# A change to a kernel

A Trainium2 kernel in raw Bass. Each change is traced through the code before it is run; then its result is given, and at the end why.

## The inputs

From the reference program:

~~~python
D_MODEL = 2048
BATCH = 1
SEQ = 256
DEPTH = 1
CONV_CH = 1024
CONV_K = 31
N_HEADS = 8
QK_NOPE = 128
QK_ROPE = 64
V_HEAD = 128
QK_HEAD = QK_NOPE + QK_ROPE
Q_LORA = 768
KV_LORA = 512
ATTN_CH = N_HEADS * V_HEAD
MIX_WIDTH = CONV_CH + ATTN_CH
IN_COLS = 2 * CONV_CH + Q_LORA + KV_LORA + QK_ROPE
ROPE_THETA = 10000.0
Q_BLOCK = 128
D_FF = ((8 * D_MODEL // 3 + 255) // 256) * 256
EPS = 1e-6
MIX_WIDTH_2 = D_MODEL
HEAD_DIM = 128
ATTN_WIDTH = MIX_WIDTH_2 // 2
ATTN_HEADS = ATTN_WIDTH // HEAD_DIM
KV_HEADS = 2
GQA_GROUP = ATTN_HEADS // KV_HEADS
WINDOW = 128
ATTN_BLOCK = 128
GLA_WIDTH = MIX_WIDTH_2 - ATTN_WIDTH
GLA_HEADS = 4
GLA_KEY_WIDTH = GLA_WIDTH // 2
GLA_DK = GLA_KEY_WIDTH // GLA_HEADS
GLA_DV = GLA_WIDTH // GLA_HEADS
GLA_DECAY_RANK = 16
GLA_GATE_NORMALIZER = 16.0
GLA_CHUNK = 64
D_FF_2 = 5632
CONV_WIDTH = 3
NORM_EPS = 1e-6
IN_TOTAL = sum(IN_WIDTHS)
_drawn_inputs = setup_inputs
def setup_inputs(seed=0):
    out = dict(first_inputs(seed))
    for name, value in second_inputs(seed + 1).items():
        if name != "x":
            out[name + "_2"] = value
    return out
def setup_inputs(seed=0):
    import zlib
    import numpy as np
    out = dict(_drawn_inputs(seed))
    spreads = {}
    factors = {'conv_ln_b': 3.958,
     'norm1_g_2': 5.277,
     'attn_q_norm_g_2': 8.0,
     'attn_k_norm_g_2': 8.0,
     'attn_sink_2': 8.0,
     'gla_ba_fwd_2': 7.547,
     'gla_ba_bwd_2': 7.451,
     'gla_out_norm_g_2': 8.0,
     'norm2_g_2': 5.915,
     'conv_b_2': 6.333}
    for name, (base, spread) in spreads.items():
        noise = np.random.default_rng([zlib.crc32(name.encode()), seed]).standard_normal(out[name].shape)
        drawn = base * np.exp(spread * noise) if base else spread * noise
        out[name] = __import__('jax').numpy.asarray(drawn.astype(out[name].dtype))
    for name, factor in factors.items():
        out[name] = (out[name] * factor).astype(out[name].dtype)
    return out
~~~

## The kernel

This version passes the check below. Parts that the changes do not touch are left out, as marked.

~~~python
from contextlib import ExitStack
import numpy as np
import concourse.bass as bass
from concourse import mybir
F32 = mybir.dt.float32
F32R = mybir.dt.float32r
I32 = mybir.dt.int32
ALU = mybir.AluOpType
ACT = mybir.ActivationFunctionType
X = mybir.AxisListType.X
P = 128
SEQ = 256
# ... lines 13 to 15 left out
NB = 512
EPS = 1e-6
RING = 4
# ... lines 19 to 33 left out
DFF = 5632
FC = DFF // P
FB = DFF // NB
# ... lines 37 to 39 left out
GH, DK, DV, RANK, CHUNK = 4, 128, 256, 16, 64
# ... lines 41 to 54 left out
SHAPES = []
def _phase(blocks, tiles, width):
    start = len(SHAPES)
    SHAPES.extend([(kc, width(b)) for b in range(blocks) for kc in tiles])
# ... lines 59 to 71 left out
T_FF1 = _phase(2 * FB, [2] * 8, lambda b: NB)
# ... lines 73 to 78 left out
T_FF2 = _phase(2 * FB, [2] * 8, lambda b: NB)
# ... lines 80 to 84 left out
SUM_AT = {(0, 6): 0, (0, 8): 1, (0, 11): 2, (0, 14): 3, (0, 16): 4,
          (1, 6): 5, (1, 8): 6, (1, 10): 7, (1, 13): 8, (1, 15): 9, (1, 18): 10, (2, 12): 11}
SUM_PAIRS = [7, 10, 13, 15, 17] + [7, 9, 12, 14, 16, 3, 18]
SUMS1 = len(SEVEN[0])
def seven_count(q, p):
    return sum(len(SEVEN[i]) for i in range(q)) + sum(i < p for i in SEVEN[q])
def sum_index(q, p):
    return SUM_PAIRS.index(p) if q == 0 else SUM_PAIRS.index(p, SUMS1)
def dn_tile(q, p, b):
# ... lines 94 to 99 stand in the diff
F_XT1, F_LAT, F_MIX1, F_XT2, F_FF1 = 0, 8, 13, 21, 29
F_XT3 = F_FF1
F_MIX2, F_XT4 = F_XT3 + 8, F_XT3 + 16
def tp_bank(F):
    return 4 + (F + (2 if F >= F_XT3 else 0)) % 4
GAINS = [("pre_mix_norm", KD), ("q_norm", QC), ("kv_norm", KVC), ("conv_b", CC), ("conv_ln_g", CC),
         ("conv_ln_b", CC), ("conv_out_norm", CC), ("attn_out_norm", CC), ("pre_ffn_norm", KD),
         ("norm1_g_2", KD), ("norm2_g_2", KD)]
# ... lines 108 to 113 left out
def build(nc, a, out):
    ctx = ExitStack()
    with ctx:
# ... lines 117 to 123 left out
        def sem(name):
            return ctx.enter_context(nc.semaphore(name))
# ... lines 126 to 130 left out
        raw = sb("raw", [P, RING, 2, NB])
        w_hi = sb("w_hi", [P, RING, 2, NB], F32R)
        w_lo = sb("w_lo", [P, RING, 2, NB], F32R)
# ... lines 134 to 202 left out
        prod_s = stage[:, 1].rearrange("p c s -> p (c s)").rearrange("p (t n) -> p t n", t=TOK)
        raw_s = gate_s
        prod_T = stage[:, 2]
        cg, cval = stage[:, 1], stage[:, 2]
        a_s = attn1[:, :, 0:NB]
        sg_s = attn1[:, :, NB:2 * NB]
        kpe = attn1[:, :, 0:3 * ROPE]
        pos = kpeT[:, 0, 0:TOK].bitcast(I32)
# ... lines 211 to 216 stand in the diff
            sem("params_landed"), sem("late_landed"), sem("grow_landed"), sem("out_landed"))
        rows_landed = sem("rows_landed")
        ident_ready, consts_ready, masks_ready = sem("ident_ready"), sem("consts_ready"), sem("masks_ready")
        rows_T, gains_ready = sem("rows_T"), sem("gains_ready")
        dve_step, act_step, pool_step = sem("dve_step"), sem("act_step"), sem("pool_step")
        ms_ready, rstd_ready, sq_done = sem("ms_ready"), sem("rstd_ready"), sem("sq_done")
        u_ready, cu_ready, cu_free = sem("u_ready"), sem("cu_ready"), sem("cu_free")
        conv_first, conv_tap = sem("conv_first"), sem("conv_tap")
        trig_arg, trig_abs, trig_done = sem("trig_arg"), sem("trig_abs"), sem("trig_done")
        at_T, at_qk, at_S, at_max, at_exp, at_PT, at_pT, at_PV, at_out = (
            sem("at_T"), sem("at_qk"), sem("at_S"), sem("at_max"), sem("at_exp"), sem("at_PT"), sem("at_pT"),
            sem("at_PV"), sem("at_out"))
        rope_ready, kpe_ready = sem("rope_ready"), sem("kpe_ready")
        qpe_half, qpe_T, qpe_copied = sem("qpe_half"), sem("qpe_T"), sem("qpe_copied")
        ln_mm, ln_dve, ln_act = sem("ln_mm"), sem("ln_dve"), sem("ln_act")
        mix_conv, conv_hi, y_ready = sem("mix_conv"), sem("conv_hi"), sem("y_ready")
        conv_silu, ln_centre, ln_square = sem("conv_silu"), sem("ln_centre"), sem("ln_square")
        first_hi, first_chunk = sem("first_hi"), sem("first_chunk")
        first_half, row_sq0 = sem("first_half"), sem("row_sq0")
        row_sq, row_y, x_new = sem("row_sq"), sem("row_y"), sem("x_new")
        ct_center, ct_free, cg_silu, prod_ready, aT_hi_ready, aT_ready, conv2_step = (
            sem("ct_center"), sem("ct_free"), sem("cg_silu"), sem("prod_ready"),
            sem("aT_hi_ready"), sem("aT_ready"), sem("conv2_step"))
        gate_turned, value_turned = sem("gate_turned"), sem("value_turned")
        comb_ready, comb_hi, comb_split, comb_used = sem("comb_ready"), sem("comb_hi"), sem("comb_split"), sem("comb_used")
        sums_ready, sums_hi, sums_split = sem("sums_ready"), sem("sums_hi"), sem("sums_split")
        ff_sums_ready, ff_sums_hi, ff_sums_split = sem("ff_sums_ready"), sem("ff_sums_hi"), sem("ff_sums_split")
        ff_ready, ff_hi, ff_split, ff_used = sem("ff_ready"), sem("ff_hi"), sem("ff_split"), sem("ff_used")
        ff_copied, ff_step, ff_added, ff_value = sem("ff_copied"), sem("ff_step"), sem("ff_added"), sem("ff_value")
        first_copied, extra_free, extra_in = sem("first_copied"), sem("extra_free"), sem("extra_in")
        turned, turn_rounded, turn_split = sem("turned"), sem("turn_rounded"), sem("turn_split")
        gl_mm, gl_act, gl_dve = sem("gl_mm"), sem("gl_act"), sem("gl_dve")
        fac_diff, fac_exp, fac_ready = sem("fac_diff"), sem("fac_exp"), sem("fac_ready")
        g_AT, g_at, g_KT, g_kt, g_SS, g_st, g_O, g_o = (
            sem("g_AT"), sem("g_at"), sem("g_KT"), sem("g_kt"), sem("g_SS"), sem("g_st"), sem("g_O"), sem("g_o"))
        mix2_ready, gate2_ready = sem("mix2_ready"), sem("gate2_ready")
        qk_normed, at_sum, half_added = sem("qk_normed"), sem("at_sum"), sem("half_added")
# ... lines 254 to 260 left out
        def a_sum(k, i):
            hi, lo = sum_slot(k)
            return hi[:, i, :], lo[:, i, :]
# ... lines 264 to 271 left out
        w_in2, w_out2, w_up2, w_down2 = (chunks(a["w_in_2"]), chunks(a["w_out_2"]), chunks(a["w_up_2"]),
                                         chunks(a["w_down_2"]))
        def landed(c0, step):
            turn = c0 // RING + 1
            return 16 * (turn + min(turn, 8 * GATES // RING)) + (16 // RING) * step
        def cols(n, w=NB):
            return bass.ts(n, w)
        def in_sbuf(eng, B, base=0):
            eng.wait_ge(gemm_free[B % 2], base + B // 2 + 1)
# ... lines 281 to 294 left out
        def _(sp):
            x_in = a["x"][0].rearrange("(t p) n -> p t n", p=P)
            def gain_loads(lo, hi):
                n = sum(k for _, k in GAINS[1:lo])
                for name, k in GAINS[lo:hi]:
                    sp.dma_start(rows[n:n + k, 0, :], a[name].rearrange("o (c p) -> (o c) p", p=P)).then_inc(params_landed, 16)
                    n += k
            def conv_loads():
                taps = a["conv_w"][0].rearrange("k (c p) -> (k c) p", p=P)
                sp.dma_start(rows[:, 1, :], taps[0:P, :]).then_inc(params_landed, 16)
                sp.dma_start(rows[0:TAPS * CC - P, 2, :], taps[P:TAPS * CC, :]).then_inc(params_landed, 16)
# ... lines 306 to 308 left out
                sp.dma_start(rows[0:2 * FC, 6, :], a["conv_b_2"].rearrange("o (c p) -> (o c) p", p=P)).then_inc(params_landed, 16)
            def other_loads():
                sp.dma_start(invf[:], a["inv_freq"].to_broadcast([P, 96])).then_inc(params_landed, 16)
                sp.dma_start(pos, a["positions"].rearrange("o (t p) -> p (o t)", p=P),
                             allow_slow_non_contiguous=True).then_inc(params_landed, 16)
                sp.dma_start(sinkb[:], a["attn_sink_2"].to_broadcast([P, HEADS])).then_inc(params_landed, 16)
            def load(c0, step, w, k0, at):
                kc, width = SHAPES[c0]
                s = c0 % RING
                if c0 >= RING:
                    sp.wait_ge(lo_ready, c0 - RING + 1 + step)
                sp.dma_start(raw[:, s, :kc, :width], w[:, k0:k0 + kc, at]).then_inc(raw_landed[s], 16)
            def load_block(c0, step, w, tiles, at):
                k0 = 0
                for n, kc in enumerate(tiles):
                    load(c0 + n, step, w, k0, at)
                    k0 += kc
            def load_gate(b, n):
                c0 = T_IN1 + 8 * b + n
                s = c0 % RING
                if c0 >= RING:
                    sp.wait_ge(lo_ready, c0 - RING + 1)
                for i in range(2):
                    at = i * CONV + b * GW
                    sp.dma_start(raw[:, s, :, cols(i, GW)], w_in[:, 2 * n:2 * n + 2, at:at + GW]).then_inc(raw_landed[s], 16)
            for n in range(2):
                sp.dma_start(x_sb[:, :, cols(n, GW)], x_in[:, :, cols(n, GW)]).then_inc(x_landed[n], 16)
                load_gate(0, n)
            for n in range(1, 4):
                sp.dma_start(x_sb[:, :, cols(n)], x_in[:, :, cols(n)]).then_inc(x_landed[n + 1], 16)
# ... lines 339 to 351 left out
            for b in range(3):
                load_block(T_IN1 + 8 * (GATES + b), 0, w_in, [2] * 8, slice(2 * CONV + b * LATW, 2 * CONV + (b + 1) * LATW))
            for b in range(3):
                load_block(T_UQ + 3 * b, 0, w_uq, [2] * 3, cols(b))
            for b in range(4):
                load_block(T_UKV + 2 * b, 0, w_ukv, [2] * 2, cols(b))
            for g, (n, i) in enumerate(OUT1_TILES):
                load(T_OUT1 + g, 0, w_out, CC * (1 - g // 16) + 2 * i, cols(n))
                if g == 9:
                    sp.wait_ge(at_T, HEADS)
                    sp.dma_start(grow_out[:], a["post_mix_norm"].to_broadcast([P, DM])).then_inc(grow_landed, 16)
            def ff1(j):
                load_block(T_FF1, 16 * j, w_gate, [2] * 8, cols(j))
                load_block(T_FF1 + 8, 16 * j, w_up, [2] * 8, cols(j))
            ff1(0)
            with sp.Fori(1, FF1_LAST + 1) as j:
                load_block(T_FF1, 16 * j, w_gate, [2] * 8, cols(j))
                for n in range(8):
                    load(T_FF1 + 8 + n, 16 * j, w_up, 2 * ((n + 7) % 8), cols(j))
            with sp.Fori(FF1_LAST + 1, FB) as j:
                ff1(j)
            def group_loads(q, w, n0):
                for p, b in dn_order():
                    load(dn_tile(q, p, b), 0, w, 2 * p, cols(n0 + b))
            group_loads(0, w_down, 0)
            for n in range(2):
                load_block(T_DN1B + 24 * n, 0, w_down, DN_TILES, cols(2 + n))
            for b, n in enumerate(B2_ORDER):
                load_block(T_IN2 + 8 * b, 0, w_in2, [2] * 8, slice(n * W2, (n + 1) * W2))
                if b == 0:
                    sp.wait_ge(row_y, 8)
                    for i, name in enumerate(("attn_q_norm_g_2", "attn_k_norm_g_2")):
                        sp.dma_start(gqk[:, i, :], a[name].to_broadcast([P, HD])).then_inc(late_landed, 16)
                    sp.dma_start(gla_g[:], a["gla_out_norm_g_2"].to_broadcast([P, DV])).then_inc(late_landed, 16)
                    for d, name in enumerate(("fwd", "bwd")):
                        sp.dma_start(wa2[0:RANK, d, :], a[f"gla_wa2_{name}_2"][0]).then_inc(late_landed, 16)
                        sp.dma_start(wa2[RANK:RANK + 1, d, :], a[f"gla_ba_{name}_2"]).then_inc(late_landed, 16)
            for g in range(16):
                load(T_OUT2 + g, 0, w_out2, CC + 2 * (g % 4), cols(g // 4))
            for g, (b, i) in enumerate(OUT2_TILES):
                load(T_OUT2 + 16 + g, 0, w_out2, 2 * PAIR_ORDER[i], cols(b))
            for n in range(8):
# ... lines 394 to 401 stand in the diff
                sp.wait_ge(row_y, 9 + n)
                sp.dma_start(out[0, :, cols(n)].rearrange("(t p) n -> p t n", p=P), x_sb[:, :, cols(n)])\
                  .then_inc(out_landed, 16)
            sp.wait_ge(row_y, 11)
            sp.dma_start(out[0, 0:P, 2 * NB:], x_sb[:, 0, 2 * NB:]).then_inc(out_landed, 16)
            for n in range(2, 4):
                sp.wait_ge(row_y, 10 + n)
                sp.dma_start(out[0, P:2 * P, cols(n)], x_sb[:, 1, cols(n)]).then_inc(out_landed, 16)
            sp.wait_ge(out_landed, 16 * 5)
# ... lines 411 to 419 left out
        def r_of(tensor, name, lo=0, n=None):
            at, k = R[name]
            return tensor[:, at + lo:at + lo + (k - lo if n is None else n)]
        @block.gpsimd
        def _(pool):
# ... lines 425 to 437 left out
            for d, (m, c) in enumerate([(-1, 1), (1, -1)]):
# ... lines 439 to 449 left out
            def rotate(part):
# ... lines 451 to 463 left out
                pool.tensor_tensor(x1, r3, r2, ALU.subtract)
                pool.tensor_tensor(x2, r4, r1, ALU.add).then_inc(rope_ready, 1)
                pool.wait_ge(rope_ready, part + 2)
            pool.wait_ge(consts_ready, 2)
            for n, name in enumerate(R_ORDER):
                pool.wait_ge(ms_ready, n + 1)
                k = R[name][1]
                pool.tensor_tensor(r_of(rstd, name), r_of(ms, name), minus_half[:, 0:k],
                                   ALU.pow).then_inc(rstd_ready, 1)
                if name in ("k", "qa"):
                    rotate([q[0] for q in QK_PARTS].index(name))
# ... lines 475 to 480 stand in the diff
                kc, width = SHAPES[c0]
                s = c0 % RING
                pe.wait_ge(lo_ready, c0 + 1 + step)
                for k in range(kc):
                    if k == 1 and second:
                        second()
                    for t in range(TOK):
                        o = banks(t, width)
                        first, last = start and k == 0, stop and k == kc - 1
                        xh, xl = A[0][:, k0 + k, t * P:(t + 1) * P], A[1][:, k0 + k, t * P:(t + 1) * P]
                        wh, wl = w_hi[:, s, k, :width], w_lo[:, s, k, :width]
                        pe.matmul(o, xh, wh, start=first, stop=False)
                        pe.matmul(o, xh, wl, start=False, stop=False)
                        mm = pe.matmul(o, xl, wh, start=False, stop=last)
                mm.then_inc(tile_used, 1)
            def gemm_by_half(c0, step, A, k0, kcs, banks, start):
                for t in range(TOK):
                    k = k0
                    for n, kc in enumerate(kcs):
                        s = (c0 + n) % RING
                        if t == 0:
                            pe.wait_ge(lo_ready, c0 + n + 1 + step)
                        for i in range(kc):
                            o = banks(t, NB)
                            first, last = start and n == 0 and i == 0, n == len(kcs) - 1 and i == kc - 1
                            xh, xl = A[0][:, k, t * P:(t + 1) * P], A[1][:, k, t * P:(t + 1) * P]
                            wh, wl = w_hi[:, s, i, :], w_lo[:, s, i, :]
# ... lines 508 to 515 left out
            def pair(p):
                return lambda t, width: ps[:, 2 * p + t, :width]
            H = (hT_hi, hT_lo)
# ... lines 519 to 526 left out
            def with_fills(c0, F, src, ready, banks):
# ... lines 528 to 530 left out
                for n in range(8):
                    if n == 0:
                        pe.wait_ge(first_chunk, 1 if F == F_XT2 else 2)
                        gemm_tile(c0, 0, H, 0, banks, True, False, lambda: pe.wait_ge(tp_free, F + 1))
                    else:
                        pe.wait_ge(tp_free, F + n + 1)
                        gemm_tile(c0 + n, 0, H, 2 * n, banks, False, n == 7)
# ... lines 538 to 583 left out
            def in1_tiles(lo, hi):
                for g in range(lo, hi):
                    b, n = divmod(g, 8)
                    if n == 0 and b >= 2:
                        pe.wait_ge(gemm_free[b % 2], b // 2)
# ... lines 589 to 601 left out
            def up_tiles(lo, hi):
                for g in range(lo, hi):
                    b, n = divmod(g, 3)
                    B = 7 + b
                    if n == 0:
                        pe.wait_ge(gemm_free[B % 2], B // 2)
# ... lines 608 to 668 left out
            def ukv_tile(g):
                b, n = divmod(g, 2)
                B = 10 + b
                if n == 0:
                    pe.wait_ge(gemm_free[B % 2], B // 2)
                pe.wait_ge(tp_free, F_LAT + 4 + n)
                gemm_tile(T_UKV + g, 0, L, QC + 2 * n, pair(B % 2), n == 0, n == 1)
            def out1_tile(g):
                n, i = OUT1_TILES[g]
                half = g // 16
                if i == 0 and half == 0:
                    pe.wait_ge(gemm_free[n % 2], 7 + n // 2)
                if i == 0 and half == 1 and n < 2:
                    pe.wait_ge(gemm_free[n], 9)
# ... lines 683 to 754 left out
            def ff_tiles(c0, step, p, lo, hi):
                for n in range(lo, hi):
                    gemm_tile(c0 + n, step, H, 2 * n, pair(p), n == 0, n == 7)
# ... lines 758 to 764 left out
            def ff_seven(j):
# ... lines 766 to 771 left out
                pe.wait_ge(lo_ready, c + 1 + step)
                three(ps[:, 4, :], a11, b11, True, True)
                three(ps[:, 0, :], a12, b21, False, True).then_inc(tile_used, 1)
                pe.wait_ge(gemm_free[1], G_FF1 + j)
                pe.wait_ge(lo_ready, c + 2 + step)
# ... lines 777 to 783 left out
            def ff_value_tile(n, j):
                c = T_FF1 + 8 + n
                pe.wait_ge(lo_ready, c + 1 + 16 * j)
# ... lines 787 to 793 left out
            with pe.Fori(1, FF1_LAST + 1) as j:
                pe.wait_ge(gemm_free[0], G_FF1 + j)
# ... lines 796 to 800 left out
            with pe.Fori(FF1_LAST + 1, FB) as j:
                pe.wait_ge(gemm_free[0], G_FF1 + j)
                ff_tiles(T_FF1, 16 * j, 0, 0, 8)
                pe.wait_ge(gemm_free[1], G_FF1 + j)
                ff_tiles(T_FF1 + 8, 16 * j, 1, 0, 8)
            A = (aT_hi, aT_lo)
            pe.wait_ge(gemm_free[0], G_FF1 + FB)
# ... lines 808 to 815 left out
            def dn_seven(q, p):
# ... lines 817 to 819 left out
                pe.wait_ge(lo_ready, ca + 1)
                three(dn_extra(q, 0), a_half(p, 0, 0), in_ring(ca, 0), first, last)
                three(dn_bank(q, 0, 0), a_half(p, 1, 0), in_ring(ca, 1), False, False).then_inc(tile_used, 1)
                pe.wait_ge(lo_ready, cb + 1)
# ... lines 824 to 836 left out
            for p, b in dn_order():
                if (p, b) == (0, 1):
                    pe.wait_ge(gemm_free[1], G_FF1 + FB)
                if (p, b) == (DN_PAIRS - 2, 0):
                    pe.wait_ge(turn_split, FB)
# ... lines 842 to 850 left out
            def in2_tiles(lo, hi):
                for g in range(lo, hi):
                    b, n = divmod(g, 8)
                    if n == 0:
                        pe.wait_ge(gemm_free[b % 2], G_IN2 + b // 2)
# ... lines 856 to 1034 left out
            pe.wait_ge(gemm_free[0], G_FF2)
            for g in range(32):
# ... lines 1037 to 1049 left out
                if g < 16:
# ... lines 1051 to 1054 left out
                    if i == 0 and b == 1:
                        pe.wait_ge(gemm_free[1], G_FF2)
# ... lines 1057 to 1066 left out
                        else:
                            pe.wait_ge(x_new, 16 + b + 1)
                if 27 <= g < 31:
                    x4_fill(g - 27)
                gemm_tile(T_OUT2 + g, 0, H, k0, pair(b % 2), i == 0, i == 3)
            for n in range(8):
                pe.wait_ge(tp_free, F_XT4 + n + 1)
                gemm_tile(T_FF2 + n, 0, H, 2 * XT4_ORDER[n], pair(0), n == 0, n == 7)
                if n < 4:
# ... lines 1076 to 1085 stand in the diff
                    for b in range(2):
                        for p in range(DN_PAIRS - 2, DN_PAIRS):
                            c = dn_tile(2, p, b)
                            if t == 0:
                                pe.wait_ge(lo_ready, c + 1)
                            three(dn_bank(2, t, b), a_half(p, 0, t), in_ring(c, 0), False, False)
                            mm = three(dn_bank(2, t, b), a_half(p, 1, t), in_ring(c, 1), False, p == DN_PAIRS - 1)
                            if t == 1:
                                mm.then_inc(tile_used, 1)
                        if t == 0:
                            mm.then_inc(first_half, 1)
            for q in (1, 2):
                for p, b in dn_order():
                    if q == 1 and (p, b) == (0, 1):
                        pe.wait_ge(gemm_free[1], G_FF2 + FB)
                    if q == 1 and (p, b) == (DN_PAIRS - 2, 0):
                        pe.wait_ge(aT_ready, FB)
# ... lines 1103 to 1110 left out
        def _(act):
            done = [0]
            def split_hi(c0, step):
                kc, width = SHAPES[c0]
                s = c0 % RING
                act.wait_ge(raw_landed[s], landed(c0, step))
                if c0 >= RING:
                    act.wait_ge(tile_used, c0 - RING + 1 + step)
                act.activation(w_hi[:, s, :kc, :width], raw[:, s, :kc, :width], ACT.Copy).then_inc(hi_ready, 1)
            def hi_upto(n):
                for g in range(done[0], n):
                    split_hi(g, 0)
                done[0] = max(done[0], n)
            def hi_tiles(c0, step, lo, hi):
                for g in range(c0 + lo, c0 + hi):
                    split_hi(g, step)
# ... lines 1127 to 1131 left out
            def fill_hi(F, dst, k, gain=None, apart=False):
                act.wait_ge(tp_ready, F + 1)
                b = tp_bank(F)
                for i in range(2):
# ... lines 1136 to 1138 left out
                    ins = act.activation(dst[:, k + i, :], ps[:, b, i * SEQ:(i + 1) * SEQ], ACT.Copy,
                                         **({"scale": gains[:, at:at + 1]} if gain else {}))
# ... lines 1141 to 1147 left out
            act.activation(gains[:, 0:KD], ps[:, 0, 0:KD], ACT.Copy).then_inc(gains_ready, 1)
            act.wait_ge(gains_ready, 1)
            for n in range(8):
                fill_hi(F_XT1 + n, hT_hi, 2 * n, ("pre_mix_norm", 2 * n))
                if n == 7:
                    act.wait_ge(rows_T, 2)
                    act.activation(gains[:, KD:G_ROWS], ps[:, 2, NB - G_ROWS + KD:NB], ACT.Copy)
                    act.activation(convw[:], ps[:, 2, 0:TAPS * CC], ACT.Copy).then_inc(gains_ready, 1)
                    act.wait_ge(rows_T, 3)
                    act.activation(conv2[:].rearrange("p k c -> p (k c)"), ps[:, 3, 0:8 * FC], ACT.Copy).then_inc(gains_ready, 1)
# ... lines 1158 to 1167 left out
            def scaled(B, gend, dst, name, at, width, func=ACT.Copy, free=True):
# ... lines 1169 to 1171 left out
                ins.then_inc(gemm_free[B % 2], 1)
            def gate_evac(b):
# ... lines 1174 to 1179 left out
                for t in range(TOK):
                    ins = act.activation(sg_s[:, t, at:at + GW], ps[:, 2 * (b % 2) + t, GW:2 * GW], ACT.Sigmoid,
                                         scale=r_of(rstd, "x0", t, 1))
                ins.then_inc(gemm_free[b % 2], 1)
            def cu_evac(b):
                act.wait_ge(cu_ready, b + 1)
                act.activation(uT[:, 2 * b:2 * b + 2, TAPS - 1:], ps[:, 6 + b % 2, :].rearrange("p (c s) -> p c s", c=2),
                               ACT.Copy).then_inc(cu_free, 1)
# ... lines 1188 to 1205 left out
            def z1_block(b):
                act.wait_ge(tile_used, T_IN1 + 8 * (b + 5))
                for t in range(TOK):
                    ins = act.activation(z1[:, t, b * 448:(b + 1) * 448], ps[:, 2 * (b % 2) + t, :448], ACT.Copy,
                                         scale=r_of(rstd, "x0", t, 1))
                ins.then_inc(gemm_free[b % 2], 1)
# ... lines 1212 to 1233 left out
            def attn1_qk(h):
# ... lines 1235 to 1237 left out
                act.activation(qkT[:, h % 2].rearrange("p i s -> p (i s)"), ps[:, 4, :], ACT.Copy).then_inc(at_qk, 1)
# ... lines 1239 to 1246 left out
            def attn1_pT(h):
# ... lines 1248 to 1250 left out
                act.activation(att1_p[:, h % 2, :], ps[:, 6, 0:3 * P], ACT.Copy).then_inc(at_pT, 1)
            def attn1_out(h):
                act.wait_ge(at_PV, h + 1)
                act.wait_ge(at_sum, h + 1)
                for t in range(TOK):
                    ins = act.activation(attn1[:, t, h * VD:(h + 1) * VD], ps[:, 7, t * P:(t + 1) * P], ACT.Copy,
                                         scale=asum[:, h % 2, 1, t:t + 1])
# ... lines 1258 to 1263 left out
            def qpe_copy(half, bank):
                act.wait_ge(qpe_T, half + 1)
                act.activation(qpeT[:, 2 * half:2 * half + 2, :].rearrange("p k s -> p (k s)"), ps[:, bank, :],
                               ACT.Copy).then_inc(qpe_copied, 1)
# ... lines 1268 to 1271 left out
            for s in range(SLOTS):
                if 0 <= s - 1 < HEADS:
                    attn1_qk(s - 1)
                if s == 0:
                    act.wait_ge(kpe_ready, 2)
                    act.activation(kpeT[:].rearrange("p e s -> p (e s)"), ps[:, 5, :], ACT.Copy).then_inc(kpe_ready, 1)
# ... lines 1278 to 1383 left out
            def silu1(j):
# ... lines 1385 to 1387 left out
                ins.then_inc(gemm_free[0], 1)
            def turn_hi(j):
                act.wait_ge(turned, j + 1)
                act.activation(aT_hi_flat[:, bass.ts(j, 4 * SEQ)], prod_T.rearrange("p c s -> p (c s)"),
                               ACT.Copy).then_inc(turn_rounded, 1)
# ... lines 1393 to 1397 left out
            act.activation(ff_s_hi[:], ff_sums[:], ACT.Copy).then_inc(ff_sums_hi, 1)
            with act.Fori(1, FF1_LAST + 1) as j:
                hi_tiles(T_FF1, 16 * j, 0, 8)
                c = T_FF1 + 8
                act.wait_ge(raw_landed[c % RING], landed(c, 16 * j))
                act.wait_ge(tile_used, c - RING + 1 + 16 * j)
                act.activation(w_hi[:, c % RING, 1, :], raw[:, c % RING, 1, :], ACT.Copy).then_inc(hi_ready, 1)
                turn_hi(j - 1)
                for i in range(2):
                    act.wait_ge(ff_ready, 2 * j - 1 + i)
                    act.activation(ff_comb_hi[:, 2 * i:2 * i + 2, :], ff_comb[:, 2 * i:2 * i + 2, :], ACT.Copy).then_inc(ff_hi, 1)
                hi_tiles(T_FF1, 16 * j, 9, 13)
                act.wait_ge(ff_used, j)
                act.activation(ff_comb[:, 0, :], ps[:, 4, :], ACT.Copy).then_inc(ff_copied, 1)
                hi_tiles(T_FF1, 16 * j, 13, 15)
                act.wait_ge(gemm_free[1], G_FF1 + j)
# ... lines 1414 to 1416 left out
            with act.Fori(FF1_LAST + 1, FB) as j:
# ... lines 1418 to 1420 left out
                act.wait_ge(gemm_free[1], G_FF1 + j)
# ... lines 1422 to 1427 left out
            def second_chunk_hi(c):
                s = c % RING
                act.wait_ge(raw_landed[s], landed(c, 0))
                act.wait_ge(tile_used, c - RING + 1)
                act.activation(w_hi[:, s, 1, :], raw[:, s, 1, :], ACT.Copy).then_inc(hi_ready, 1)
            def sums_round(k):
# ... lines 1434 to 1436 left out
                act.activation(sum_slot(k)[0], sum_work(k)[1][:], ACT.Copy).then_inc(sums_hi, 1)
            def comb_round(n):
                for i in range(2):
                    act.wait_ge(comb_ready, 2 * n + i + 1)
                    act.activation(w_comb_hi[:, 2 * i:2 * i + 2, :], w_comb[:, 2 * i:2 * i + 2, :], ACT.Copy).then_inc(comb_hi, 1)
            def group_hi(q):
                for p, b in dn_order():
# ... lines 1444 to 1454 left out
                    if (p, b) == (SEVEN[q][-1] + 3, 0):
                        act.wait_ge(comb_used, 2 * seven_count(q, p))
                        act.activation(w_comb[:, 0, :], dn_extra(q, 0), ACT.Copy).then_inc(first_copied, 1)
# ... lines 1458 to 1475 left out
            def z2_block(p):
                n = B2_ORDER[p]
                act.wait_ge(tile_used, T_IN2 + 8 * (p + 1))
                for t in range(TOK):
                    ins = act.activation(z2[:, t, n * W2:(n + 1) * W2], ps[:, 2 * (p % 2) + t, :W2], ACT.Copy,
                                         scale=r_of(rstd, "x2", t, 1))
                ins.then_inc(gemm_free[p % 2], 1)
# ... lines 1483 to 1488 left out
            act.activation(lrT[0:RANK].rearrange("p d s -> p (d s)"), ps[0:RANK, 4, :], ACT.Copy).then_inc(gl_act, 1)
# ... lines 1490 to 1516 left out
            for d in range(2):
# ... lines 1518 to 1524 left out
                act.activation(fac[:, d, 3], fac[:, d, 3], ACT.Exp, scale=-S16).then_inc(fac_exp, 1)
# ... lines 1526 to 1530 left out
            for i in range(2):
                act.activation(qT2[:, 2 * i:2 * i + 2, :], ps[:, 4 + i, :].rearrange("p (h s) -> p h s", h=2), ACT.Copy,
                               scale=float(DK) ** -0.5)
# ... lines 1534 to 1550 left out
            def k_copy(h):
# ... lines 1552 to 1554 left out
                act.activation(ktok[:].rearrange("p d t k -> p (d t k)"), ps[:, 5, :], ACT.Copy).then_inc(g_kt, 1)
# ... lines 1556 to 1565 left out
            def split_copy(F, pair_at, bank, after=None):
# ... lines 1567 to 1569 left out
                act.activation(hT_hi[:, 2 * pair_at:2 * pair_at + 2, :], ps[:, bank, :].rearrange("p (c s) -> p c s", c=2),
                               ACT.Copy).then_inc(tp_hi, 1)
            for g in range(43, 80):
# ... lines 1573 to 1583 left out
                if g == 76:
                    act.wait_ge(kpe_ready, 4)
                    act.activation(kaT[:].rearrange("p g s -> p (g s)"), ps[:, 6, :], ACT.Copy).then_inc(kpe_ready, 1)
# ... lines 1587 to 1590 left out
            for g in range(32):
# ... lines 1592 to 1596 left out
                if g % 4 == 2 and g // 4 < 4:
# ... lines 1598 to 1601 left out
                    act.activation(att2_q[:, p % 2].rearrange("p k s -> p (k s)"), ps[:, 4, :], ACT.Copy).then_inc(at_qk, 1)
# ... lines 1603 to 1605 left out
                if g % 2 == 1:
                    i = (g - 5) // 2
                    if 0 <= i < HEADS:
# ... lines 1609 to 1611 left out
                        act.activation(att2_p[:, i % 2].rearrange("p k s -> p (k s)"), ps[:, 6, :], ACT.Copy).then_inc(at_pT, 1)
# ... lines 1613 to 1616 left out
                    if 0 <= i < HEADS:
# ... lines 1618 to 1623 left out
                        for t in range(TOK):
                            ins = act.activation(att2_s[:, e, t, :], ps[:, 5, t * SEQ:(t + 1) * SEQ], ACT.Exp,
                                                 bias=amax[:, e, t, 2:3], scale=float(HD) ** -0.5,
# ... lines 1627 to 1629 left out
                if g % 2 == 0 and 0 <= i < HEADS:
# ... lines 1631 to 1633 left out
                    for t in range(TOK):
                        ins = act.activation(z2[:, t, h * HD:(h + 1) * HD],
                                             ps[:, 7, e * SEQ + t * HD:e * SEQ + (t + 1) * HD], ACT.Copy,
                                             scale=asum[:, e, 1, t:t + 1])
# ... lines 1638 to 1640 left out
                hi_upto(min(T_OUT2 + g + 2, T_FF2))
            for n in range(3, 8):
                if n >= 4:
                    act.wait_ge(tile_used, T_FF2)
                fill_hi(F_XT4 + n, hT_hi, 2 * XT4_ORDER[n], ("norm2_g_2", 2 * XT4_ORDER[n]))
                hi_upto(T_FF2 + n + 1)
            x_squares(20, lambda t: y_out[:, t * DM:(t + 1) * DM], "x3", T_FF2)
            act.wait_ge(rstd_ready, r_count("x3"))
            def copy2(j, half):
                act.wait_ge(tile_used, T_FF2 + 8 + 8 * half + 16 * j)
                for t in range(TOK):
                    ins = act.activation(raw_s[:, t, :], ps[:, 2 * half + t, :], ACT.Copy, scale=r_of(rstd, "x3", t, 1))
                ins.then_inc(gemm_free[half], 1)
            def center2(j, half, val=val_T):
                act.wait_ge(value_turned if half else gate_turned, j + 1)
                dst = cg if half == 0 else cval
                for c in range(4):
                    k = 4 * j + c + FC * half
                    src = val[:, c, :] if half else gate_T[:, c, :]
                    ins = act.activation(dst[:, c, :], src, ACT.Identity, scale=conv2[:, 1, bass.ts(k, 1)], bias=conv2[:, 3, bass.ts(k, 1)])
                    if c % 2:
                        ins.then_inc(ct_center, 1)
            def silu2(j):
                act.wait_ge(ct_free, 2 * j + 1)
                act.activation(cg[:], cg[:], ACT.Silu).then_inc(cg_silu, 1)
            def hidden_hi(j):
                act.wait_ge(prod_ready, j + 1)
                act.activation(aT_hi_flat[:, bass.ts(j, 4 * SEQ)], cg[:].rearrange("p c s -> p (c s)"), ACT.Copy)\
                   .then_inc(aT_hi_ready, 1)
# ... lines 1670 to 1688 stand in the diff
            hi_upto(T_DN2 + 3)
            copy2(FB - 1, 1)
            hi_upto(T_DN2 + 6)
            silu2(FB - 1)
            hi_upto(T_DN2 + 8)
            center2(FB - 1, 1, val_end)
            hi_upto(T_DN2 + 11)
            hidden_hi(FB - 1)
            hi_upto(T_DN2 + 12)
            for q in (1, 2):
                group_hi(q)
        @block.vector
# ... lines 1701 to 1712 stand in the diff
                done[0] = max(done[0], n)
            def lo_tiles(c0, step, lo, hi):
                for g in range(c0 + lo, c0 + hi):
                    split_lo(g, step)
            def step(ins):
                count[0] += 1
                ins.then_inc(dve_step, 1)
                dve.wait_ge(dve_step, count[0])
            def fill_lo(F, hi, lo, k, gain=None, apart=0):
                b = tp_bank(F)
                for i in range(2):
# ... lines 1724 to 1730 left out
                    h = hi[:, k + i, :].bitcast(F32)
                    if gain:
                        at = G_AT[gain[0]] + gain[1] + i
                        ins = dve.scalar_tensor_tensor(out=lo[:, k + i, :], in0=src, scalar=gains[:, at:at + 1],
                                                       in1=h, op0=ALU.mult, op1=ALU.subtract)
                    else:
                        ins = dve.tensor_tensor(lo[:, k + i, :], src, h, ALU.subtract)
# ... lines 1738 to 1740 left out
            def mean_sq(name, width, src=None):
                dve.tensor_scalar(r_of(ms, name), r_of(ss, name) if src is None else src, 1.0 / width, EPS, ALU.mult,
# ... lines 1743 to 1747 left out
            def turn_strips(dst, src, lo, hi):
                for n in range(lo, hi):
# ... lines 1750 to 1760 left out
            def gate_u(b):
                in_sbuf(dve, b)
                u = a_s[:, :, cols(b % 2, GW)]
                dve.tensor_tensor(u, u, sg_s[:, :, cols(b % 2, GW)], ALU.mult).then_inc(u_ready, 1)
# ... lines 1765 to 1875 left out
            def attn1_lo(h):
                dve.wait_ge(tp_hi, F_MIX1 + h + 1)
                at = G_AT["attn_out_norm"] + h
                dve.scalar_tensor_tensor(out=hT_lo[:, CC + h, :], in0=ps[:, 7, SEQ:2 * SEQ], scalar=gains[:, at:at + 1],
                                         in1=hT_hi[:, CC + h, :].bitcast(F32), op0=ALU.mult,
                                         op1=ALU.subtract).then_inc(tp_free, 1)
# ... lines 1882 to 2024 left out
            def product(j):
                dve.wait_ge(gemm_free[0], G_FF1 + 1 + j)
# ... lines 2027 to 2030 left out
                ins.then_inc(gemm_free[1], 1)
            aT_hi_flat = aT_hi[:].rearrange("p c s -> p (c s)")
            aT_lo_flat = aT_lo[:].rearrange("p c s -> p (c s)")
            def turn_lo(j):
                dve.wait_ge(turn_rounded, j + 1)
                dve.tensor_tensor(aT_lo_flat[:, bass.ts(j, 4 * SEQ)], prod_T.rearrange("p c s -> p (c s)"),
                                  aT_hi_flat[:, bass.ts(j, 4 * SEQ)].bitcast(F32),
                                  ALU.subtract).then_inc(turn_split, 1)
            def ff_sums_all():
# ... lines 2040 to 2046 left out
                dve.tensor_tensor(s4, a12, s2, ALU.subtract).then_inc(ff_sums_ready, 1)
                dve.wait_ge(ff_sums_hi, 1)
                dve.tensor_tensor(ff_s_lo[:], ff_sums[:], ff_s_hi[:].bitcast(F32), ALU.subtract).then_inc(ff_sums_split, 1)
            def ff_combine(j):
# ... lines 2051 to 2056 left out
                dve.tensor_tensor(t3, raw[:, sb_, 1, :], raw[:, sb_, 0, :], ALU.subtract).then_inc(ff_ready, 1)
                dve.wait_ge(ff_ready, 2 * j - 1)
                dve.tensor_tensor(t2, raw[:, sb_, 1, :], t1, ALU.subtract).then_inc(ff_step, 1)
                dve.wait_ge(ff_step, 3 * j - 2)
                dve.tensor_tensor(t4, raw[:, sa, 1, :], t2, ALU.subtract).then_inc(ff_ready, 1)
            def ff_combine_rest(j):
                c = T_FF1 + 8
                dve.wait_ge(hi_ready, c + 1 + 16 * j)
                dve.tensor_tensor(w_lo[:, c % RING, 1, :], raw[:, c % RING, 1, :], w_hi[:, c % RING, 1, :].bitcast(F32),
                                  ALU.subtract).then_inc(lo_ready, 1)
                for i in range(2):
                    dve.wait_ge(ff_hi, 2 * j - 1 + i)
                    dve.tensor_tensor(ff_comb_lo[:, 2 * i:2 * i + 2, :], ff_comb[:, 2 * i:2 * i + 2, :],
                                      ff_comb_hi[:, 2 * i:2 * i + 2, :].bitcast(F32), ALU.subtract).then_inc(ff_split, 1)
# ... lines 2071 to 2089 left out
            def ff_turn(j, after, seven):
# ... lines 2091 to 2094 left out
                for n in range(4):
                    lo_tiles(T_FF1, 16 * j, 3 + n, 4 + n)
                    if n == 0:
                        dve.wait_ge(gemm_free[1], G_FF1 + j)
# ... lines 2099 to 2126 left out
            for n in range(4):
                lo_upto(T_DN1 + 4 + n)
                if n == 0:
                    dve.wait_ge(gemm_free[1], G_FF1 + FB)
# ... lines 2131 to 2134 left out
            def second_chunk_lo(c):
                s = c % RING
                dve.wait_ge(hi_ready, c + 1)
                dve.tensor_tensor(w_lo[:, s, 1, :], raw[:, s, 1, :], w_hi[:, s, 1, :].bitcast(F32),
                                  ALU.subtract).then_inc(lo_ready, 1)
            def sums(k):
# ... lines 2141 to 2149 left out
                dve.tensor_tensor(s4, a12, s2, ALU.subtract).then_inc(sums_ready, 1)
            def sums_rest(k):
                dve.wait_ge(sums_hi, k + 1)
                hi, lo = sum_slot(k)
                dve.tensor_tensor(lo, sum_work(k)[1][:], hi.bitcast(F32), ALU.subtract).then_inc(sums_split, 1)
            def combine(q, p):
                n = seven_count(q, p)
                sa, sb_ = dn_tile(q, p, 0) % RING, dn_tile(q, p, 1) % RING
                for b in range(2):
                    c = dn_tile(q, p, b)
                    dve.wait_ge(raw_landed[c % RING], landed(c, 0))
# ... lines 2161 to 2164 left out
                dve.tensor_tensor(t3, raw[:, sb_, 1, :], raw[:, sb_, 0, :], ALU.subtract).then_inc(comb_ready, 1)
# ... lines 2166 to 2169 left out
                dve.tensor_tensor(t4, raw[:, sa, 1, :], t2, ALU.subtract).then_inc(comb_ready, 1)
            def comb_rest(n):
                for i in range(2):
                    dve.wait_ge(comb_hi, 2 * n + i + 1)
                    dve.tensor_tensor(w_comb_lo[:, 2 * i:2 * i + 2, :], w_comb[:, 2 * i:2 * i + 2, :],
                                      w_comb_hi[:, 2 * i:2 * i + 2, :].bitcast(F32), ALU.subtract).then_inc(comb_split, 1)
# ... lines 2176 to 2368 left out
            def split_rest(F, pair_at, bank):
                dve.wait_ge(tp_hi, F + 1)
                dve.tensor_tensor(hT_lo[:, 2 * pair_at:2 * pair_at + 2, :], ps[:, bank, :].rearrange("p (c s) -> p c s", c=2),
                                  hT_hi[:, 2 * pair_at:2 * pair_at + 2, :].bitcast(F32), ALU.subtract).then_inc(tp_free, 1)
# ... lines 2373 to 2377 left out
            for g in range(32):
# ... lines 2379 to 2417 left out
                lo_upto(min(T_OUT2 + g + 2, T_FF2))
            fill_lo(F_XT4 + 3, hT_hi, hT_lo, 2 * XT4_ORDER[3], ("norm2_g_2", 2 * XT4_ORDER[3]))
            lo_upto(T_FF2 + 1)
            half_add(T_OUT2 + 32, 1, x_new)
            for n in range(4, 8):
                lo_upto(T_FF2 + n - 1)
                fill_lo(F_XT4 + n, hT_hi, hT_lo, 2 * XT4_ORDER[n], ("norm2_g_2", 2 * XT4_ORDER[n]))
            lo_upto(T_FF2 + 10)
            dve.wait_ge(sq_done, 11)
            mean_sq("x3", DM)
            lo_upto(T_FF2 + 12)
            dve.wait_ge(gemm_free[0], G_FF2 + 1)
            for n in range(4):
                lo_upto(T_FF2 + 13 + n)
                ins = turn_strips(gate_T[:], raw_s, 4 * n, 4 * n + 4)
            ins.then_inc(gate_turned, 1)
            def value_strips(j, dst, n):
                if n == 0:
                    dve.wait_ge(gemm_free[1], G_FF2 + 1 + j)
# ... lines 2437 to 2456 left out
                                                       scalar=conv2[:, 2, bass.ts(k, 1)], in1=dst[:, c, 0:SEQ - 1],
                                                       op0=ALU.mult, op1=ALU.add)
                ins.then_inc(ct_free, 1)
            def product2(j):
                dve.wait_ge(cg_silu, j + 1)
                dve.wait_ge(ct_free, 2 * j + 2)
                dve.tensor_tensor(cg[:], cg[:], cval[:], ALU.mult).then_inc(prod_ready, 1)
            def hidden_lo(j):
# ... lines 2465 to 2481 stand in the diff
                dve.wait_ge(ct_free, 2 * j)
                for n in range(4):
                    lo_tiles(T_FF2, 16 * j, 12 + n, 13 + n)
                    ins = turn_strips(gate_T[:], raw_s, 4 * n, 4 * n + 4)
                ins.then_inc(gate_turned, 1)
            done[0] = T_DN2
            lo_upto(T_DN2 + 2)
            taps2(FB - 1, 0)
            for n in range(4):
                lo_upto(T_DN2 + 4 + n)
                value_strips(FB - 1, val_end, n)
            lo_upto(T_DN2 + 8)
            taps2(FB - 1, 1, val_end)
            product2(FB - 1)
            lo_upto(T_DN2 + 12)
            hidden_lo(FB - 1)
            def half_row(q, t, b):
                x = x_sb[:, t, cols(2 * q - 2 + b)]
# ... lines 2500 to 2535 left out
~~~

## The check

Each version is built for the chip and then run in the instruction-level simulator with its race detector on. The run must end, and the outputs must be finite and agree with the reference within bounds. A version can fail by a data race, a semaphore race, a deadlock, NaN or inf, wrong values, a read of memory that it has not written, or a refusal by the build. The simulator fills memory that was never written with NaN and refuses most reads of bytes that still belong to an earlier tile. The race detector takes semaphore waits and drains, with what follows from them, as order. Queue order serves between TensorE's matmuls and transposes, except in the row-tile case below; on another engine it does not order a compute instruction's write after an earlier compute instruction's read, whatever the distance. It also counts as data races, when nothing orders them, two engines on one PSUM bank and 32-partition quadrant, reads included; two matmuls from different row tiles of one tiling mode into one bank and quadrant; and two Pool instructions in which different Q7 cores both read or both write the same 16 partitions, the cores being counted from each operand's start partition. A wait on an engine's compute instruction covers its earlier compute instructions. Most reads of SBUF or PSUM bytes last written under another tensor's name are refused, padding included.

## Change 1, to the kernel above

~~~diff
--- before.py
+++ after.py
@@ -94,6 +94,7 @@
     return DN_GROUP[q] + (2 * b + p if p < 2 else 2 * p + b)
 def dn_order():
     return [(0, 0), (1, 0), (0, 1), (1, 1)] + [(p, b) for p in range(2, DN_PAIRS) for b in range(2)]
+ADDED = [4, 6, 9, 11]
 G_FF1 = 9
 G_IN2 = G_FF1 + FB
 G_FF2 = G_IN2 + 5
@@ -211,6 +212,8 @@
         raw_landed = [sem(f"raw_landed{s}") for s in range(RING)]
         hi_ready, lo_ready, tile_used = sem("hi_ready"), sem("lo_ready"), sem("tile_used")
         gemm_free = [sem("gemm_free0"), sem("gemm_free1")]
+        negated, pool_seen, sp_seen = sem("negated"), sem("pool_seen"), sem("sp_seen")
+        lo_added = [sem(f"lo_added{s}") for s in range(RING)]
         tp_ready, tp_hi, tp_free = sem("tp_ready"), sem("tp_hi"), sem("tp_free")
         x_landed = [sem(f"x_landed{n}") for n in range(5)]
         params_landed, late_landed, grow_landed, out_landed = (
@@ -394,8 +397,11 @@
                 load(T_FF2 + n, 0, w_up2, 2 * XT4_ORDER[n], cols(0))
             load_block(T_FF2 + 8, 0, w_up2, [2] * 8, cols(FB))
             with sp.Fori(1, FB) as j:
-                load_block(T_FF2, 16 * j, w_up2, [2] * 8, cols(j))
-                load_block(T_FF2 + 8, 16 * j, w_up2, [2] * 8, cols(j + FB))
+                for n in range(16):
+                    if n - RING in ADDED:
+                        sp.wait_ge(lo_added[n % RING], 16 * j)
+                        sp.sem_inc(sp_seen)
+                    load(T_FF2 + n, 16 * j, w_up2, 2 * (n % 8), cols(j + FB * (n // 8)))
             for q in (1, 2):
                 group_loads(q, w_down2, 2 * q - 2)
             for n in range(2):
@@ -475,6 +481,11 @@
                 if name == "qc":
                     rotate(2)
                     rotate(3)
+            with pool.Fori(1, FB) as j:
+                for i, n in enumerate(ADDED):
+                    pool.wait_ge(negated, 4 * j - 3 + i)
+                    pool.sem_inc(pool_seen)
+                    pool.dma_start(w_lo[:, n % RING], raw[:, n % RING], accum_op=ALU.add).then_inc(lo_added[n % RING], 16)
         @block.tensor
         def _(pe):
             def gemm_tile(c0, step, A, k0, banks, start, stop, second=None):
@@ -1076,10 +1087,12 @@
                     x4_fill(n + 4)
             ff_tiles(T_FF2 + 8, 0, 1, 0, 8)
             with pe.Fori(1, FB) as j:
-                pe.wait_ge(gemm_free[0], G_FF2 + j)
-                ff_tiles(T_FF2, 16 * j, 0, 0, 8)
-                pe.wait_ge(gemm_free[1], G_FF2 + j)
-                ff_tiles(T_FF2 + 8, 16 * j, 1, 0, 8)
+                for half in range(2):
+                    pe.wait_ge(gemm_free[half], G_FF2 + j)
+                    for n in range(8 * half, 8 * half + 8):
+                        if n in ADDED:
+                            pe.wait_ge(lo_added[n % RING], 16 * j)
+                        gemm_tile(T_FF2 + n, 16 * j, H, 2 * (n % 8), pair(half), n % 8 == 0, n % 8 == 7)
             pe.wait_ge(gemm_free[0], G_FF2 + FB)
             def dn2_last():
                 for t in range(TOK):
@@ -1670,19 +1683,24 @@
             hi_upto(T_FF2 + 11)
             copy2(0, 0)
             hi_upto(T_FF2 + 16)
+            def up2_hi(j, lo, hi):
+                for n in range(lo, hi):
+                    split_hi(T_FF2 + n, 16 * j)
+                    if n in ADDED:
+                        act.activation(w_lo[:, n % RING], raw[:, n % RING], ACT.Copy, scale=-1.0).then_inc(negated, 1)
             with act.Fori(1, FB) as j:
-                hi_tiles(T_FF2, 16 * j, 0, 2)
+                up2_hi(j, 0, 2)
                 center2(j - 1, 0)
-                hi_tiles(T_FF2, 16 * j, 2, 3)
+                up2_hi(j, 2, 3)
                 copy2(j - 1, 1)
-                hi_tiles(T_FF2, 16 * j, 3, 6)
+                up2_hi(j, 3, 6)
                 silu2(j - 1)
-                hi_tiles(T_FF2, 16 * j, 6, 8)
+                up2_hi(j, 6, 8)
                 center2(j - 1, 1)
-                hi_tiles(T_FF2, 16 * j, 8, 11)
+                up2_hi(j, 8, 11)
                 copy2(j, 0)
                 hidden_hi(j - 1)
-                hi_tiles(T_FF2, 16 * j, 11, 16)
+                up2_hi(j, 11, 16)
             done[0] = T_DN2
             hi_upto(T_DN2 + 2)
             center2(FB - 1, 0)
@@ -1701,12 +1719,12 @@
         def _(dve):
             done = [0]
             count = [0]
-            def split_lo(c0, step):
+            def split_lo(c0, step, tiles=1):
                 kc, width = SHAPES[c0]
                 s = c0 % RING
                 dve.wait_ge(hi_ready, c0 + 1 + step)
                 dve.tensor_tensor(w_lo[:, s, :kc, :width], raw[:, s, :kc, :width],
-                                  w_hi[:, s, :kc, :width].bitcast(F32), ALU.subtract).then_inc(lo_ready, 1)
+                                  w_hi[:, s, :kc, :width].bitcast(F32), ALU.subtract).then_inc(lo_ready, tiles)
             def lo_upto(n):
                 for g in range(done[0], n):
                     split_lo(g, 0)
@@ -2465,17 +2483,21 @@
                 dve.wait_ge(aT_hi_ready, j + 1)
                 dve.tensor_tensor(aT_lo_flat[:, bass.ts(j, 4 * SEQ)], cg[:].rearrange("p c s -> p (c s)"),
                                   aT_hi_flat[:, bass.ts(j, 4 * SEQ)].bitcast(F32), ALU.subtract).then_inc(aT_ready, 1)
+            def up2_lo(j, lo, hi):
+                for n in range(lo, hi):
+                    if n not in ADDED:
+                        split_lo(T_FF2 + n, 16 * j, 2 if n + 1 in ADDED else 1)
             with dve.Fori(1, FB) as j:
-                lo_tiles(T_FF2, 16 * j, 0, 2)
+                up2_lo(j, 0, 2)
                 taps2(j - 1, 0)
-                lo_tiles(T_FF2, 16 * j, 2, 3)
+                up2_lo(j, 2, 3)
                 for n in range(4):
-                    lo_tiles(T_FF2, 16 * j, 3 + n, 4 + n)
+                    up2_lo(j, 3 + n, 4 + n)
                     value_strips(j - 1, val_T, n)
-                lo_tiles(T_FF2, 16 * j, 7, 8)
+                up2_lo(j, 7, 8)
                 taps2(j - 1, 1)
                 product2(j - 1)
-                lo_tiles(T_FF2, 16 * j, 8, 12)
+                up2_lo(j, 8, 12)
                 hidden_lo(j - 1)
                 dve.wait_ge(gemm_free[0], G_FF2 + 1 + j)
                 dve.wait_ge(aT_ready, j)
~~~

### Trace

1. The diff, hunk by hunk.
- `ADDED = [4, 6, 9, 11]`: four tile numbers inside each group of 16 up-projection tiles.
- New semaphores `negated`, `pool_seen`, `sp_seen`, `lo_added[0..3]`.
- SP loop: before loading tiles 8, 10, 13, 15 it waits on `lo_added[n % RING]`, then loads as before.
- Pool loop: per trip, four accumulating DMAs from `raw[:, n % RING]` into `w_lo[:, n % RING]`.
- PE loop: a wait on `lo_added[n % RING]` before tiles 4, 6, 9, 11; banks still `pair(half)`.
- ACT: `up2_hi` splits as before and, for an added tile, writes `w_lo[:, n % RING]` with `scale=-1.0`.
- DVE: `split_lo` gets a `tiles` increment; `up2_lo` skips added tiles and counts 2 on the tile before each.

2. Arithmetic intended. ACT writes `-raw` into an F32R tensor, so the value is rounded as `w_hi` is, giving -hi. The DMA then adds `raw`, leaving raw - hi, which is the low part. The DMA is issued from GpSimd; the Trainium skill's DMA page ties accumulate and cast (a float32r destination always casts) to that engine. Both operands are SBUF, 128 partitions with 2 × 512 elements each. The operands are legal as far as the lines show.

3. Counts of `lo_ready`. Tiles 3, 5, 8 and 10 add 2; tiles 4, 6, 9, 11 add none; the other eight add 1. The sum is 4·2 + 8·1 = 16 per trip, equal to the 16 of the old loop. Waits at `c0 + 1 + step` for an added tile pass one split early, and `lo_added` is meant to cover the rest. No count stalls.

4. Counts of `negated` and `lo_added`. Trip 1: pool waits 1, 2, 3, 4; trip 5: 17 to 20; trip 10: 37 to 40. ACT increments four times per trip in the order 4, 6, 9, 11. `ADDED` modulo 4 is 0, 2, 1, 3, so each `lo_added` gets 16 per trip: 16, 80 and 160 at trips 1, 5 and 10, matching `16 * j`. SP at tiles 8, 10, 13, 15 uses indices 0, 2, 1, 3, the same semaphores. The counting closes.

5. Could the new waits form a cycle? Tile 4's DMA needs its negation, which needs its raw load and `tile_used` of tile 0. Tile 8's load needs tile 4's DMA. PE tile 4 needs the same DMA. None of these needs a later tile. No cycle is visible.

6. Do the buffer indices name the tile's own slot? `load`, `split_hi`, `split_lo` and `gemm_tile` use `s = c0 % RING` with `c0 = T_FF2 + n`. The new accesses use `n % RING`. They agree only if `T_FF2` is a multiple of 4. The definitions before `T_FF1` are partly left out, but tile indices are bounded by the printed loads: `landed` computes `turn = c0 // RING + 1`, so each index must be loaded exactly once, contiguously from 0, with the gate tiles (whose DMAs count double) first.

7. Counting tiles up to `T_FF2`.
- IN1: `z1_block(b)` waits for `8 * (b + 5)` tiles, so there are 4 gate blocks and 3 latent blocks: 7 · 8 = 56.
- UQ: `load_block(T_UQ + 3 * b, 0, w_uq, [2] * 3, cols(b))` for three b: 9.
- UKV: four blocks of two: 8.
- OUT1: w_out has 2048 rows, 8 tiles for each of 4 column blocks, two halves of 16: 32.
- `T_FF1` is thus 56 + 9 + 8 + 32 = 105.
- FF1: `_phase(2 * FB, [2] * 8, ...)` with FB = 11: 176, so 281.
- DN1 group: 44 chunks make 22 pairs, two blocks: 44, so 325.
- DN1B: stride 24 for two blocks: 48, so 373.
- IN2: `range(43, 80)` ends at 80: 453.
- OUT2: `range(32)`: 32, so `T_FF2` is 485.
485 % 4 = 1. All phases but UQ are multiples of 4, so the 9 tiles of UQ shift everything after them. Only an unseen extra load could alter this.

8. Consequence on trip 1. Tile n sits in slot (n + 1) % 4. Tile 3 is in slot 0, tile 4 in slot 1, tile 0 in slot 1. For n = 4, `split_hi(T_FF2 + 4, 16)` fills `w_hi` slot 1, but `act.activation(w_lo[:, n % RING], raw[:, n % RING], ACT.Copy, scale=-1.0)` writes slot 0, which belongs to tile 3.

9. Is that write ordered with the DVE's work on slot 0? DVE writes `w_lo` slot 0 in `split_lo(T_FF2 + 3, 16, 2)` after `hi_ready` counts tile 3. ACT, between `split_hi` of tile 3 and the negation of tile 4, waits only for `raw_landed[1]` and for `tile_used` of tile 0. The load of tile 4 waits for `lo_ready` of tile 0. None of these reaches the low split of tile 3. Two engines therefore write the same bytes with no order between them: a data race.

10. The PE side of the same slot. `gemm_tile` of tile 3 reads `w_lo` slot 0 after `lo_ready`, and ACT does not wait for `tile_used` of tile 3 before overwriting it. The accumulating DMA then writes slot 0 again after `negated` alone, also unordered with tile 3's matmuls. Tile 4's matmul meanwhile reads slot 1, whose low part is still tile 0's, so the values would be wrong as well.

11. Other added tiles. n = 6 lives in slot 3 but touches slot 2, which holds tile 5; n = 9 lives in slot 2 but touches slot 1, tile 8; n = 11 lives in slot 0 but touches slot 3, tile 10. Each meets the preceding tile's DVE split in the same way, every trip. The wait `sp.wait_ge(lo_added[n % RING], 16 * j)` before loading tile 8 refills slot 1, whereas the slot the DMA read was 0, refilled by tile 7 on `lo_ready` of tile 3 alone; `raw` slot 0 is exposed too.

12. Had `T_FF2` been a multiple of 4, `tile_used` of tile 0 would free the slot, `negated` would order the DMA after ACT, and `lo_added` would order PE and the next load. The scheme itself is sound; the index is what breaks it.

13. Weighing. Waits and counts close, so a hang is not expected. The wrong slot makes ACT and DVE both write `w_lo` slot 0 in trip 1 without order, on every schedule; the stale low parts come later as wrong values. The forecast is a data race, with residual doubt only over the left-out phase definitions.

Verdict before the run: it fails with a data race (chance of passing: 14 in 100).

### Result

The version failed with a data race.

~~~text
RaceCondition: Single-core race (core 0)
WRITE(w_lo) without proper synchronization with prior op WRITE(w_lo) which is DVE instruction #1581, but this WRITE is only synchronized with DVE instructions through #1570.
Prior Instruction I-13955 : DVE TensorTensor out=[dt.float32r@w_lo_set:[[4096, 128], [1, 1024]]] in=[dt.float32@raw_set:[[4096, 128], [1, 1024]], dt.float32@w_hi_set:[[4096, 128], [1, 1024]]] op=AluOpType.subtract  update:S[lo_ready]+=2
Current Instruction I-10900 : ACT Activation out=[dt.float32r@w_lo_set:[[4096, 128], [1, 1024]]] in=[dt.float32@raw_set:[[4096, 128], [1, 1024]], 0, -1, 0] func=ActivationFunctionType.Copy  update:S[negated]++1
~~~

## Trying a fix

Steps 7 to 9 found it: the DVE subtract with `lo_ready` += 2 (I-13955, #1581) and the ACT Copy with scale -1 (I-10900) write one `w_lo` slot. ACT is synchronized only through #1570. ACT and Pool buffer indices need `T_FF2 + n`; `lo_added` labels already pair by tile.

~~~diff
--- before.py
+++ after.py
@@ -486,5 +486,6 @@
                     pool.wait_ge(negated, 4 * j - 3 + i)
                     pool.sem_inc(pool_seen)
-                    pool.dma_start(w_lo[:, n % RING], raw[:, n % RING], accum_op=ALU.add).then_inc(lo_added[n % RING], 16)
+                    s = (T_FF2 + n) % RING
+                    pool.dma_start(w_lo[:, s], raw[:, s], accum_op=ALU.add).then_inc(lo_added[n % RING], 16)
         @block.tensor
         def _(pe):
@@ -1688,5 +1689,6 @@
                     split_hi(T_FF2 + n, 16 * j)
                     if n in ADDED:
-                        act.activation(w_lo[:, n % RING], raw[:, n % RING], ACT.Copy, scale=-1.0).then_inc(negated, 1)
+                        s = (T_FF2 + n) % RING
+                        act.activation(w_lo[:, s], raw[:, s], ACT.Copy, scale=-1.0).then_inc(negated, 1)
             with act.Fori(1, FB) as j:
                 up2_hi(j, 0, 2)
~~~

With the tile's own slot, `tile_used` of the tile four earlier frees `w_lo` for ACT, `negated` orders the DMA, and `lo_added` orders PE and the refill of `raw`. All counts stay as they were. The remaining risk is one the race hid: the accumulating DMA casts into float32r, and if the source were rounded before the add, the low part would vanish and values could drift. A pass is more likely than not. Chance of passing: 80 in 100.

The patched version passed the check.

The run confirms the slot cure: the race is gone, and the values stay within bounds, so the rounding risk did not show as an error there; the patched version was not run on a chip. The patch cures the fault and gives up none of the change or its overlap. The `lo_added` indices may stay: SP, Pool and PE all use the tile's own `n % RING`, one semaphore per added tile. Neither hunk was tested alone.

## Why change 1 failed

The rule comes from the check: two engines' writes of the same bytes need an order that comes from semaphore waits or drains. Before the change, DVE alone wrote `w_lo` in this loop, through `split_lo` with `s = c0 % RING`, so the low splits of neighbouring tiles could not meet on two engines.

A chip would be harmed (not run): engines run unsynchronized, per the Trainium skill's architecture page. Tile 3's matmuls could read -hi, and tile 4's own slot keeps tile 0's low part.

The trace in hindsight. Steps 6 to 9 decided it, and they hold: the two slot formulas, `T_FF2` modulo 4, and the missing order between ACT and the DVE split. The sum recounts: 56 + 9 + 8 + 32 + 176 + 44 + 48 + 80 + 32 = 485. The increments recount to 16 per trip.

The result fits a remainder of 1, which the left-out phase definitions had kept likely only. Step 10's stale low part and step 11's exposed `raw` slot are gone from the patched version, which addresses the tile's own slot; neither was run by itself. Step 12's view that the scheme is sound is borne out by that version's pass in the simulator, with the semaphore indices left as they were.

To carry over. When a change adds accesses to a ring that existing helpers index by a global tile number, compute the phase's starting index modulo the ring size before accepting a loop-local index.
